# A change to a kernel

A Trainium2 kernel in raw Bass. Each change is traced through the code before it is run; then its result is given, and at the end why.

## The inputs

From the reference program:

~~~python
D_MODEL = 1024
BATCH = 1
SEQ = 1024
DEPTH = 1
DEC_BATCH = 1
DEC_SEQ = 32
PAST_LEN = 256
CHUNK = 64
Q_BLOCK = 128
EPS = 1e-6
DA_HEADS = 4
DA_DK = 64
DA_DV = 2 * DA_DK
DA_QK = DA_HEADS * 2 * DA_DK
DA_WIDTH = DA_HEADS * DA_DV
GLA_HEADS = 4
GLA_DK = 64
GLA_DV = 128
GLA_KW = GLA_HEADS * GLA_DK
GLA_VW = GLA_HEADS * GLA_DV
GLA_GATE_RANK = 16
GLA_TAU = 16.0
IN_SIZES = (DA_QK, DA_QK, DA_WIDTH, DA_WIDTH, GLA_KW, GLA_KW, GLA_VW, GLA_VW, GLA_GATE_RANK, 2 * D_MODEL)
D_IN = sum(IN_SIZES)
kernel_name = "hybrid_diffattn_gla_streaming_step"
_drawn_inputs = setup_inputs
def setup_inputs(seed: int = 0) -> dict:
    key = jax.random.key(seed)
    ks = jax.random.split(key, 20)
    f32 = jnp.float32
    nrm = lambda k, shape, s: (jax.random.normal(k, shape, f32) * s)
    return {
        "x_prompt": nrm(ks[0], (BATCH, SEQ, D_MODEL), 1.0),
        "x_sample": nrm(ks[1], (DEC_BATCH, DEC_SEQ, D_MODEL), 1.0),
        "cache_k": nrm(ks[2], (DEPTH, DEC_BATCH, PAST_LEN, DA_HEADS, 2, DA_DK), 1.0),
        "cache_v": nrm(ks[3], (DEPTH, DEC_BATCH, PAST_LEN, DA_HEADS, DA_DV), 1.0),
        "state_gla": nrm(ks[4], (DEPTH, DEC_BATCH, GLA_HEADS, GLA_DK, GLA_DV), 1.0),
        "norm_in_g": 1.0 + nrm(ks[5], (DEPTH, D_MODEL), 0.02),
        "w_in": nrm(ks[6], (DEPTH, D_MODEL, D_IN), D_MODEL ** -0.5),
        "w_alpha_up": nrm(ks[7], (DEPTH, GLA_GATE_RANK, GLA_KW), GLA_GATE_RANK ** -0.5),
        "b_alpha": nrm(ks[8], (DEPTH, GLA_KW), 0.1),
        "lambda_q1": nrm(ks[9], (DEPTH, DA_DK), 0.1),
        "lambda_k1": nrm(ks[10], (DEPTH, DA_DK), 0.1),
        "lambda_q2": nrm(ks[11], (DEPTH, DA_DK), 0.1),
        "lambda_k2": nrm(ks[12], (DEPTH, DA_DK), 0.1),
        "da_norm_g": 1.0 + nrm(ks[13], (DEPTH, DA_DV), 0.02),
        "gla_norm_g": 1.0 + nrm(ks[14], (DEPTH, GLA_DV), 0.02),
        "w_branch_a": nrm(ks[15], (DEPTH, DA_WIDTH, D_MODEL), DA_WIDTH ** -0.5),
        "w_branch_b": nrm(ks[16], (DEPTH, GLA_VW, D_MODEL), GLA_VW ** -0.5),
        "w_out": nrm(ks[17], (DEPTH, D_MODEL, D_MODEL), D_MODEL ** -0.5),
        "norm_final_g": 1.0 + nrm(ks[18], (D_MODEL,), 0.02),
    }
def setup_inputs(seed=0):
    import zlib
    import numpy as np
    out = dict(_drawn_inputs(seed))
    spreads = {}
    factors = {'lambda_q1': 31.112,
     'lambda_k1': 45.773,
     'lambda_k2': 31.752,
     'da_norm_g': 37.558,
     'gla_norm_g': 30.898,
     'norm_final_g': 8.416,
     'lambda_q2': 8.0}
    for name, (base, spread) in spreads.items():
        noise = np.random.default_rng([zlib.crc32(name.encode()), seed]).standard_normal(out[name].shape)
        drawn = base * np.exp(spread * noise) if base else spread * noise
        out[name] = __import__('jax').numpy.asarray(drawn.astype(out[name].dtype))
    for name, factor in factors.items():
        out[name] = (out[name] * factor).astype(out[name].dtype)
    return out
~~~

## The kernel

This version passes the check below. Parts that the changes do not touch are left out, as marked.

~~~python
from contextlib import ExitStack
import numpy as np
import concourse.bass as bass
from concourse import mybir
D = 1024
SEQ, DEC, PAST = 1024, 32, 256
T = SEQ + DEC
P = 128
KD_ = D // P
TT = SEQ // P
NTT = TT + 1
TH = T // 3
H = 4
DK, DV = 64, 128
GDK, GDV = 64, 128
RANK = 16
EPS = 1e-6
SCALE = DK ** -0.5
LAM_INIT = 0.8 - 0.6
NLEV = 7
NCO = 3
NFI = NLEV - NCO
MIDL = 4
KC = T + PAST
O_DQ, O_DK, O_DV, O_DG = 0, 512, 1024, 1536
O_GQ, O_GK, O_GV, O_GG = 2048, 2304, 2560, 3072
O_GA, O_MG = 3584, 3600
BIG = -1e30
DRAIN = (2, 3, 3, 2)
A_SPLITS = {0: 0, 1: 1, 3: 2, 6: 3, 8: 4, 10: 5, 11: 6, 13: 7, 15: 8, 17: 9, 19: 10}
LATE = [("b", 0), ("b", 1), ("b", 2), ("b", 3), ("a", 0), ("a", 1), ("o", 0), ("o", 1), ("a", 2), ("o", 2), ("o", 3), ("o", 4),
        ("a", 3), ("o", 5), ("o", 6), ("o", 7)]
STEPS = H * NTT
COLS = {"ga": O_GA, "gk": O_GK, "gq": O_GQ, "gv": O_GV, "gg": O_GG, "mg": O_MG,
        "dq": O_DQ, "dk": O_DK, "dv": O_DV, "dg": O_DG}
X_ORDER = """sq0 ms0 xn0 sq1 ms1 sq2 ms2 xn1 xn2 gain hi0 hi1 lo0 xt0,0 xt0,1 xt0,2 xt0,3 lo1 sq3 ms3 unit0,0,0
# ... lines 37 to 39 left out
XG = [range(3 * g, 3 * g + 3) for g in range(3)]
G_KEPT = 2 * 2 * 8 * P + NTT * 2 * GDV + 2 * T + 2 * P + 2 * NLEV * 64 + 3 * 2 * P + 2 * T + NTT * 2 * P + 2 * P + (NLEV + 2) * P + NLEV * 64 + 4 * GDV
REST = G_KEPT - (3 * T + KC + (NTT + 2) * DV + 3 * SEQ + 2 * TT * P + 3 * DV)
OSC = 2.0 ** -40
OCLAMP = 2.0 ** 60
LAM_BOUND = 2.0 ** 110
OINF = 2.0 ** 48
def ntok(i):
    return P if i < TT else DEC
def levels(n):
    return [l for l in range(NLEV) if (64 >> l) < n]
def groups(nt):
    return [range(b, min(b + 4, nt)) for b in range(0, nt, 4)]
def key_tiles(i):
    if i < TT:
        return [(P * k, P, k) for k in range(i + 1)]
    return [(0, DEC, TT), (DEC, P, TT + 1), (DEC + P, P, TT + 2)]
def cols_of(i):
    return (0, P * (i + 1)) if i < TT else (SEQ, DEC + PAST)
def phases():
    def heads(h):
        return [("dv", h), ("dq", h), ("dk", h), ("dg", h)]
    def mg(a, b):
        return [("mg", n) for n in range(a, b)]
# ... lines 64 to 71 left out
def projection_tiles():
    return [(k, i, COLS[k] + P * i) for part in phases().values() for k, i in part]
def unit_no(t, th):
    return 2 * th + t if t < 2 else 3 * t + th
def units_done(t):
    return unit_no(t, 2) + 1
# ... lines 78 to 81 left out
    def whole(kind, i):
        for th in range(3):
            unit(kind, i, th)
    def flush():
        while later:
            stages.append(later.pop(0))
# ... lines 88 to 121 left out
    def shares(units, weights):
        out, done = [], 0
        for n in range(len(weights)):
            upto = round(len(units) * sum(weights[:n + 1]) / sum(weights))
            out.append(units[done:upto])
            done = upto
        return out
# ... lines 129 to 175 left out
        def at_step(n):
            return divmod(n, NTT) if 0 <= n < STEPS else None
# ... lines 178 to 205 left out
    def load(s):
        return sum(w * len(key_tiles((s - n) % NTT)) for n, w in ((0, 2), (1, 1), (2, 2)))
# ... lines 208 to 239 left out
def branch_pieces():
    return [(h, 0, T, NTT) for h in range(H - 1)] + [(H - 1, TH * th, TH * (th + 1), -(-TH * (th + 1) // P)) for th in range(3)]
def hybrid_kernel(nc, a, o):
    F = mybir.dt.float32
    R = mybir.dt.float32r
    ALU = mybir.AluOpType
    ACT = mybir.ActivationFunctionType
    AX = mybir.AxisListType
    tiles = projection_tiles()
    stages = stage_list(tiles)
    NP_ = len(tiles)
    ft_tiles = [t for t, (k, _, _) in enumerate(tiles) if k not in ("ga", "gk", "gq", "dq", "dk")]
    ft_no = {t: n for n, t in enumerate(ft_tiles)}
    silu_no = {t: n for n, t in enumerate([t for t in ft_tiles if tiles[t][0] in ("gg", "dg")])}
    NFT = 2
# ... lines 255 to 277 left out
    def x_rows(i):
        return xp[0, P * i:P * (i + 1), :] if i < TT else xs[0, :, :]
    y_p, y_s, nk_p, nv_p, ng_p, nk_s, nv_s, ng_s = o
    tanh_dram = nc.dram_tensor("merge_tanh_scratch", (16, P, T), F, kind="Internal").ap()
    ob_dram = nc.dram_tensor("gla_branch_scratch", (P, H * T), F, kind="Internal").ap()
    ctx = ExitStack()
    with ctx:
        def sem(name):
            return ctx.enter_context(nc.semaphore(name))
        def keep(name, shape, dt=F):
            return ctx.enter_context(nc.sbuf_tensor(name, shape, dt))
# ... lines 289 to 298 left out
        FT = [keep(f"feature_stage{s}", [P, T]) for s in range(NFT)]
        inner = ExitStack()
        OAB = inner.enter_context(nc.sbuf_tensor("branch_out", [P, H, T], F))
        inner.close()
        BLA = keep("da_branch_lo", [P, H, T], R)
        stat = keep("stats", [P, 64])
        sm = keep("softmax_stats", [P, 4, 8])
        def region(build):
            inner = ExitStack()
            got = build(lambda name, shape, dt=F: inner.enter_context(nc.sbuf_tensor(name, shape, dt)))
            inner.close()
            return got
        def region_a(kind):
            inner = ExitStack()
            def al(name, shape, dt=R):
                return inner.enter_context(nc.sbuf_tensor(name, shape, dt))
            if kind == "x":
                got = (al("x_hi", [P, KD_, T]), al("x_lo", [P, KD_, T]))
            elif kind == "gla_branch":
                got = (al("mix_b", [P, KD_, T], F), al("gla_branch_hi", [P, H, T]), al("gla_branch_lo", [P, H, T]))
            else:
                got = (al("mixed_hi", [P, KD_, T]), al("w_out_hi1", [P, KD_, 512]), al("w_out_lo1", [P, KD_, 512]))
            return inner, got
# ... lines 322 to 329 left out
        g = region(lambda al: dict(
            E=[al(f"decays{s}", [P, 8, P]) for s in range(2)], QE=[al(f"q_decayed{s}", [P, 8, P]) for s in range(2)],
            GV=al("gla_v", [P, NTT, 2 * GDV]), GG=al("gla_gate", [P, 2, T]),
            KDT=[al(f"k_to_end{s}", [P, P]) for s in range(2)], ML=al("level_scores", [P, 2, NFI, 64]), KD=al("k_decayed_to_end", [P, P]), REST0=al("recurrent_pad0", [P, 2 * NCO * 64 - P]),
            KSQ=al("square_junk", [P, 2, GDV]), AT=al("gla_scores", [P, 2, P]), ON=al("gla_out", [P, 2, GDV]),
            GK=al("gla_k", [P, T]), GQ=al("gla_q", [P, T]), LA=al("log_alpha", [P, NTT, 2 * P]),
            LAH=al("log_alpha_hi", [P, P], R), LAL=al("log_alpha_lo", [P, P], R),
            GM=al("running_sums", [P, P], R), MK=al("level_masks", [P, NFI, 64]), CM=al("coarse_mask", [P, P]),
            BC=al("log_decay", [P, P]), REST=al("recurrent_pad", [P, NCO * 64 + (NLEV - 1) * P]),
            S=al("state", [P, 2, GDV]), SS=al("state_sample", [P, 2, GDV]),
            GAF=al("gate_rank", [2 * RANK, T]), GA=al("gate_rank_stacked", [6 * RANK, T], R),
            WUF=al("w_alpha", [6 * RANK, 2 * P]), WU=al("w_alpha_stacked", [6 * RANK, 2 * P], R),
            LW=al("log_alpha_work", [P, NTT * 2 * P])))
        def attention(al):
            low = dict(
                GATE=[al(f"da_gate{s}", [P, T]) for s in range(2)], Q1=al("da_q1", [P, T]), K1=al("da_k1", [P, KC]),
                V1=al("da_v1", [P, NTT + 2, DV]),
                P0=[al(f"probs0_{s}", [P, SEQ]) for s in range(2)], P1=al("probs1", [P, SEQ]),
                AT=[al(f"probsT{s}", [P, TT, P]) for s in range(2)],
                OS=al("da_out", [P, DV]), OC=al("da_out_scaled", [P, DV]), ONA=al("da_out_normed", [P, DV]))
            al("recurrent_rest", [P, REST - H * T])
            low["OBS"] = al("gla_branch_stage", [P, H, T])
            high = dict(
                Q0=al("da_q0", [P, T]), K0=al("da_k0", [P, KC]), V0=al("da_v0", [P, NTT + 2, DV]),
                CK=al("cache_k_stage", [P, 2, P]), MR=al("chunk_mask", [P, P + 64]), TM=al("tokens_stage", [P, NTT, P]))
            both = {**low, **high}
            return {**both, **{x: [both[x + "0"], both[x + "1"]] for x in "QKV"}}
        t_ = region(attention)
        GMF = g["LW"][:, 0:P]
        LW9 = g["LW"][:, :].rearrange("p (i f) -> p i f", i=NTT)
        def final_products(al):
            got = al("mixed_lo", [P, KD_, T], R), al("w_out_hi0", [P, KD_, 512], R)
            al("mix_pad", [P, TH])
            al("da_branch_pad", [P, G_KEPT - H * T - KD_ * T - KD_ * 512 - TH])
            got += (al("da_branch_hi", [P, H, T], R), al("w_out_lo0", [P, KD_, 512], R))
            al("gate_place", [P, 2 * P + P + 64 + NTT * P + T + KC + (NTT + 2) * DV - KD_ * 512])
            return got
        MXL, WOH0, BHA, WOL0 = region(final_products)
        WOH, WOL = (WOH0, WOH1), (WOL0, WOL1)
        MXS = BHA[:, :, :].rearrange("p h t -> p (h t)")[:, 0:KD_ * 2 * DEC].rearrange("p (k b t) -> p k b t", k=KD_, b=2)
        PJ = [ctx.enter_context(nc.psum_tensor(f"proj_bank{s}", [P, 512], F)) for s in range(2)]
        SC = ctx.enter_context(nc.psum_tensor("score_banks", [P, 4, 512], F))
        TB = [ctx.enter_context(nc.psum_tensor(f"turn_bank{b}", [P, 512], F)) for b in range(2)]
        s_gin = sem("norm_in_loaded")
        s_gaint = sem("norm_in_transposed")
        s_gain = sem("norm_in_gain_set")
        s_ident = sem("identity_loaded")
        s_const = sem("consts_loaded")
        s_half = sem("minus_half_set")
        s_dwork = sem("dve_chain")
        s_xload = [sem(f"x_rows_loaded{s}") for s in range(NTT)]
        s_xss = sem("x_sumsq")
        s_xms = sem("x_meansq")
        s_xrs = sem("x_rstd")
# ... lines 384 to 437 left out
        s_lam = sem("lambda_done")
        s_lame = sem("lambda_exp")
        s_obld = sem("gla_branch_loaded")
        s_bh = sem("gla_branch_hi")
        s_xldone = sem("x_lo_thirds_used")
        s_bl = sem("gla_branch_lo")
        s_ah = sem("da_branch_hi")
        s_al = sem("da_branch_lo")
        s_bunit = sem("gla_branch_product_done")
        s_bout = sem("gla_branch_product_out")
        s_tld = [sem(f"merge_tanh_loaded{s}") for s in range(3)]
        s_aunit = sem("da_branch_product_done")
        s_mixa = sem("mix_a")
        s_mix = sem("mix_done")
        s_mxh = sem("mixed_hi_written")
        s_mxl = sem("mixed_lo_written")
        s_mxs = sem("sample_stationary_set")
        s_gconst = sem("gla_consts_loaded")
        s_mrld = sem("chunk_mask_loaded")
        s_gfin = sem("final_gain_loaded")
        s_xres = [sem(f"residual_loaded{s}") for s in range(3)]
        s_y = sem("out_product_done")
        s_y2 = sem("residual_added")
        s_yss = sem("y_sumsq")
        s_yms = sem("y_meansq")
        s_yrs = sem("y_rstd")
        s_yo = sem("y_written")
        s_yst = [sem(f"y_stored{s}") for s in range(3)]
        block = ctx.enter_context(nc.Block())
        LATE_POOL = NP_ + 5
        NM = NP_ + KD_
        NW = NM + KD_
        pieces = branch_pieces()
        def filled(eng, st):
            eng.wait_ge(s_full[bank_of[st]], nth[st])
        def freed(eng, st):
            eng.wait_ge(s_free[bank_of[st]], nth[st])
        def psum3(bank, n, c):
            return bank[:, 0:n * c].rearrange("p (a b) -> p a b", a=n)
# ... lines 477 to 479 left out
        def store_y(sp, i):
            sp.wait_ge(s_yo, i + 1)
            dst = y_p[0, P * i:P * (i + 1), :] if i < TT else y_s[0, :, :]
            if i < TT:
                sp.dma_start(dst, OAB_rows[i % 3][0:ntok(i), :]).then_inc(s_yst[i % 3], 16)
                return
            for e in range(2):
                sp.wait_ge(s_yo, i + 1 + e)
                c = slice(512 * e, 512 * (e + 1))
                sp.dma_start(dst[:, c], OAB_rows[i % 3][0:ntok(i), c]).then_inc(s_yst[i % 3], 16)
        def raw_ready(eng, w):
            eng.wait_ge(s_raw[w % 2], sum(32 if NP_ <= v and LATE[v - NP_][0] != "o" else 16 for v in range(w % 2, w + 1, 2)))
        GAW = w_hi[0][:, :, :].rearrange("p k n -> p (k n)")[:, 0:KD_ * 4 * RANK].rearrange("p (k b n) -> p k b n", k=KD_, b=4)
        def halves(w):
            if w == 0:
                return GAW[:, :, 0, :], GAW[:, :, 1, :]
            kind, i = LATE[w - NP_] if w >= NP_ else ("in", w)
            if kind == "o":
                c = slice(P * (i % 4), P * (i % 4 + 1))
                return WOH[i // 4][:, :, c], WOL[i // 4][:, :, c]
            slot = i % 2 if kind == "in" else (NP_ + i) % 2
            return w_hi[slot][:, :, :], w_lo[slot][:, :, :]
# ... lines 502 to 518 left out
        def split_lo(w):
            dve_.wait_ge(s_whi, w + 1)
            nc.vector.tensor_tensor(halves(w)[1], raw[w % 2][:, :, 0:P if w else RANK], halves(w)[0].bitcast(F),
                                    ALU.subtract).then_inc(s_wlo, 1)
        def split_lo_late(w):
            pool_.wait_ge(s_whi, w + 1)
            if w == LATE_POOL:
                pool_.wait_ge(s_wlo, w)
            nc.gpsimd.tensor_tensor(halves(w)[1], raw[w % 2][:, :, :], halves(w)[0].bitcast(F),
                                    ALU.subtract).then_inc(s_wlo, 1)
        def tok(i):
            return slice(P * i, P * i + ntok(i))
        def second(ap, l, n):
            half = 64 >> l
            return ap.rearrange("p (b two w) -> p b two w", two=2, w=half)[:, 0:n // (2 * half), 1, :]
        act_, dve_, pool_ = nc.scalar, nc.vector, nc.gpsimd
        mg_slots = [ft_no[ft_at["mg", i]] % NFT for i in (14, 15)]
        gates = [t_["TM"][:, :, :].rearrange("p i f -> p (i f)")[:, 0:T], FT[mg_slots[0]][:, :], FT[mg_slots[1]][:, :]]
        def evac_parts(i, gr):
            if i < TT:
                return [(P, gr[0], gr[-1] + 1)]
            return [(DEC, 0, 1), (P, 1, 3)]
        @block.sync
        def _(sp):
# ... lines 543 to 559 left out
            def load_cache_v(h):
                sp.dma_start(t_["V"][h % 2][:, NTT:NTT + 2, :], a["cache_v"][0, 0, :, h, :]
                             .rearrange("(i p) d -> p i d", p=P)).then_inc(s_cvld, 16)
            def load_x(i):
                sp.dma_start(rows[i][0:ntok(i), :], x_rows(i)).then_inc(s_xload[i], 16)
            for i in range(3):
                load_x(i)
            sp.dma_start(ident[:, :], a["c_ident"]).then_inc(s_ident, 16)
            sp.dma_start(gin[0:KD_, 0:P], a["norm_in_g"].rearrange("l (k p) -> (l k) p", p=P)).then_inc(s_gin, 16)
            load_w(0)
# ... lines 570 to 576 left out
            sp.dma_start(norm_g[:, 1:2], a["gla_norm_g"].rearrange("l p -> p l")).then_inc(s_const, 16)
            sp.dma_start(GMF, a["c_running_sums"]).then_inc(s_gconst, 16)
            sp.dma_start(g["MK"][:, :, :], a["c_level_masks"]).then_inc(s_gconst, 16)
            sp.dma_start(g["CM"][:, :], a["c_coarse_mask"]).then_inc(s_gconst, 16)
            sp.wait_ge(s_gateset, 1)
            for r in (0, RANK, 2 * RANK, 4 * RANK):
# ... lines 583 to 585 left out
            for st in stages:
# ... lines 587 to 614 left out
                elif kind == "tokens" and st[2] == 2 and tiles[st[1]][0] != "gv":
# ... lines 616 to 621 left out
                    else:
                        dp_, ds_ = dp[0, 0, :, h, :].rearrange("(i p) d -> p i d", p=P), ds[0, 0, :, h, :]
                    rows_ = t_["TM"] if tk == "dk" else t_["V"][h % 2]
                    sp.dma_start(dp_, rows_[:, 0:TT, :]).then_inc(s_tmst, 16)
                    sp.dma_start(ds_, rows_[0:DEC, TT, :]).then_inc(s_tmst, 16)
                elif kind == "obload":
                    sp.wait_ge(s_obst, 16)
                    sp.dma_start(t_["OBS"][:, :, :].rearrange("p h t -> p (h t)"), ob_dram).then_inc(s_obld, 16)
                elif kind == "gate":
                    n = st[1]
                    if n == 0:
                        sp.wait_ge(s_tmst, 32 * 2 * H)
                        for s in range(NFT):
                            sp.wait_ge(s_mgst[s], 16 * (seen[s] - (s == mg_slots[1])))
                    elif n < 3:
                        sp.wait_ge(s_mgst[mg_slots[n - 1]], 16 * seen[mg_slots[n - 1]])
                    elif n <= KD_ + 2:
                        sp.wait_ge(s_bout, 3 * (n - 2))
                    else:
                        sp.wait_ge(s_mixa, 3 * (n - KD_ - 2))
                    sp.dma_start(gates[n % 3], tanh_dram[KD_ * (1 - n // KD_) + n % KD_, :, :]).then_inc(s_tld[n % 3], 16)
                elif kind == "cload":
                    h = st[1]
                    if h == 0:
                        sp.wait_ge(s_laset, 1)
                        sp.dma_start(t_["MR"][:, :], a["c_chunk_mask"]).then_inc(s_mrld, 16)
                    else:
                        filled(sp, ("cache", h - 1))
                    sp.dma_start(t_["CK"][:, :, :], a["cache_k"][0, 0, :, h, :, :]
                                 .rearrange("(i p) m d -> p i (m d)", p=P)).then_inc(s_ckld, 16)
                    if h == 0:
                        load_cache_v(0)
                elif kind == "vload":
                    h = st[1]
                    if h >= 2:
                        filled(sp, ("aV", h - 2, NTT - 1))
                    load_cache_v(h)
            sp.wait_ge(s_aunit, 3 * KD_)
            for i in range(2):
                sp.dma_start(OAB_rows[i][0:ntok(i), :], x_rows(i)).then_inc(s_xres[i], 16)
            sp.dma_start(G_bc, a["norm_final_g"].rearrange("(a n) -> a n", a=1)
                         .partition_broadcast(P)[:, 0, :]).then_inc(s_gfin, 16)
            for i in range(2, NTT):
                if i >= 3:
# ... lines 666 to 675 left out
        def _(act):
            def square_x(i):
                act.wait_ge(s_xload[i], 16)
                n = ntok(i)
                if i:
                    act.wait_ge(s_xss, i)
                nc.scalar.activation(FT[0][0:n, 0:D], rows[i][0:n, :], ACT.Square,
                                     accum_out=stat[0:n, i:i + 1]).then_inc(s_xss, 1)
            for st in stages:
# ... lines 685 to 689 left out
                elif kind == "xt":
                    q, k = st[1], st[2]
                    b = KD_ * q + k
                    cols = slice(P * XG[q][0], min(P * (XG[q][-1] + 1), T))
                    act.wait_ge(s_xt, b + 1)
                    if b == 0:
                        act.wait_ge(s_gain, 1)
                    nc.scalar.activation(XH[:, k, cols], SC[:, b % 4, 0:cols.stop - cols.start], ACT.Copy,
                                         scale=gain[:, k:k + 1]).then_inc(s_xh, 1)
                elif kind == "lam":
# ... lines 700 to 703 left out
                elif kind == "unit" and st[3] == 1:
                    t, th = st[1], st[2]
                    tk, i, _ = tiles[t]
                    u = unit_no(t, th)
                    cols = slice(TH * th, TH * (th + 1))
                    bank = PJ[u % 2][:, 0:TH]
                    if th == 0 and t in ft_no and ft_no[t] >= NFT:
# ... lines 711 to 745 left out
                elif kind == "gr":
                    th = st[1]
                    cols = slice(TH * th, TH * (th + 1))
                    if th == 0:
                        act.wait_ge(s_gateset, 1)
# ... lines 751 to 755 left out
                elif kind == "la":
                    LW = LW9
# ... lines 758 to 760 left out
                    act.wait_ge(s_gm, 1)
                    z8 = SC[:, :, :].rearrange("p b (i f) -> p (b i) f", f=2 * P)
                    nc.scalar.activation(LW[:, 0:TT, :], z8, ACT.Abs).then_inc(s_ab, 1)
                    nc.scalar.activation(LW[0:DEC, TT, :], turn[0:DEC, 0:2 * P], ACT.Abs).then_inc(s_ab, 1)
                elif kind == "la2":
                    LW = LW9
# ... lines 767 to 769 left out
                elif kind == "la3":
                    LW = LW9
# ... lines 772 to 793 left out
                elif kind == "gE":
# ... lines 795 to 797 left out
                    E = g["E"][k % 2]
# ... lines 799 to 840 left out
                elif kind == "aunit":
                    f, th = st[1], st[2]
                    v = 3 * f + th
                    act.wait_ge(s_mix, v + 1)
                    nc.scalar.activation(MXH[:, f, TH * th:TH * (th + 1)], SC[:, v % 4, 0:TH], ACT.Copy).then_inc(s_mxh, 1)
                elif kind == "cache":
                    h = st[1]
                    filled(act, st)
                    nc.scalar.activation(t_["K"][h % 2][:, T:KC], turn[:, 0:PAST], ACT.Copy).then_inc(free, 1)
                elif kind == "aS":
                    h, i = st[1], st[2]
# ... lines 852 to 938 left out
        def _(dve):
            chain = [0]
            def link(ins):
                chain[0] += 1
                ins.then_inc(s_dwork, 1)
                dve.wait_ge(s_dwork, chain[0])
# ... lines 945 to 951 left out
            def mean_square(i):
                n = ntok(i)
                dve.wait_ge(s_xss, i + 1)
                if i >= 2:
                    dve.wait_ge(s_xrs, i - 1)
                nc.vector.tensor_scalar(stat[0:n, 16 + i % 2:17 + i % 2], stat[0:n, i:i + 1], 1.0 / D, EPS,
                                        ALU.mult, ALU.add).then_inc(s_xms, 1)
            u_last = 3 * KD_
            def mixed_lo(v):
                f, th = divmod(v, 3)
                cols = slice(TH * th, TH * (th + 1))
                dve.wait_ge(s_mxh, v + 1)
                nc.vector.tensor_tensor(MXL[:, f, cols], SC[:, v % 4, 0:TH], MXH[:, f, cols].bitcast(F),
                                        ALU.subtract).then_inc(s_mxl, 1)
            for st in stages:
# ... lines 967 to 1009 left out
                elif kind == "la":
                    LA, LW = g["LA"], LW9
# ... lines 1012 to 1016 left out
                elif kind == "la3":
                    LA, LW = g["LA"], LW9
# ... lines 1019 to 1048 left out
                elif kind == "gE":
                    j, c = st[1], st[2]
                    k, n = NTT * j + c, ntok(c)
                    E = g["E"][k % 2]
# ... lines 1053 to 1061 left out
                    for p, (l0, l1) in enumerate(((levels(n)[0], MIDL), (MIDL, NLEV))):
# ... lines 1063 to 1065 left out
                        if p == 0:
                            nc.vector.tensor_copy(stat[:, 40 + k % 2:41 + k % 2], E[:, NLEV, n - 1:n])
                        link(nc.vector.tensor_tensor(g["QE"][k % 2][:, l0:lq, 0:n], E[:, l0:lq, 0:n],
                                                     q_now.broadcast_to([P, lq - l0, n]), ALU.mult))
                        nc.vector.tensor_tensor(E[:, l0:l1, 0:n], E[:, l0:l1, 0:n],
                                                k_now.broadcast_to([P, l1 - l0, n]), ALU.mult).then_inc(s_qk, 1)
                elif kind == "gL":
# ... lines 1073 to 1075 left out
                    L = slice(ls[0], NFI)
                    ML, AT = g["ML"], g["AT"]
                    dve.wait_ge(s_gdg, k + 1)
                    if k:
                        dve.wait_ge(s_gatt, k)
                    nc.vector.tensor_tensor(AT[0:n, :, 0:n], SC[0:n, 0:2, 0:n],
                                            g["CM"][0:n, 0:n].unsqueeze(1).broadcast_to([n, 2, n]),
                                            ALU.mult).then_inc(s_gdiag, 1)
                    dve.wait_ge(s_gl, k + 1)
                    for e in range(2 if n < P else 1):
                        if n < P:
                            link(nc.vector.tensor_tensor(
                                ML[0:n, e, L, 0:n // 2],
                                SC[0:n, 2 + e, 0:NFI * 64].rearrange("p (l t) -> p l t", l=NFI)[:, L, 0:n // 2],
                                g["MK"][0:n, L, 0:n // 2], ALU.mult))
                        else:
                            link(nc.vector.tensor_tensor(
                                ML[:, :, :, :].rearrange("p e l t -> p e (l t)"), SC[:, 2:4, 0:NFI * 64],
                                g["MK"][:, :, :].rearrange("p l t -> p (l t)").unsqueeze(1)
                                .broadcast_to([P, 2, NFI * 64]), ALU.mult))
                elif kind == "gA":
# ... lines 1097 to 1099 left out
                    ML, AT = g["ML"], g["AT"]
                    for l in ls:
# ... lines 1102 to 1105 left out
                        if l != ls[-1]:
                            link(last)
                    last.then_inc(s_gatt, 1)
                elif kind == "gO":
# ... lines 1110 to 1115 left out
                    S = g["S"] if c < TT else g["SS"]
                    bs = bank_of["gS", j, c]
                    for e in range(2):
                        r = slice(64 * e, 64 * e + 64)
                        up = TB[bs][r, GDV * e:GDV * (e + 1)]
                        if c == 0:
# ... lines 1122 to 1136 left out
                elif kind == "bsplit":
                    cols = slice(TH * st[1], TH * (st[1] + 1))
                    dve.wait_ge(s_bh, st[1] + 1)
                    nc.vector.tensor_tensor(BLB[:, :, cols], t_["OBS"][:, :, cols], BHB[:, :, cols].bitcast(F),
# ... lines 1141 to 1146 left out
                elif kind == "bunit":
                    f, th = st[1], st[2]
                    u = 3 * f + th
                    cols = slice(TH * th, TH * (th + 1))
                    dve.wait_ge(s_bunit, u + 1)
                    dve.wait_ge(s_tld[f % 3], 16 * (f // 3 + 1))
                    nc.vector.scalar_tensor_tensor(out=MB[:, f, cols], in0=gates[f % 3][:, cols], scalar=1.0, in1=PJ[u % 2][:, 0:TH],
                                                   op0=ALU.add, op1=ALU.mult).then_inc(s_bout, 1)
                elif kind == "aunit":
                    f, th = st[1], st[2]
                    v = 3 * f + th
                    cols = slice(TH * th, TH * (th + 1))
                    dve.wait_ge(s_aunit, v + 1)
                    if v == 0:
                        dve.wait_ge(s_tmst, 32 * 2 * H)
                    dve.wait_ge(s_tld[(KD_ + f) % 3], 16 * ((KD_ + f) // 3 + 1))
                    nc.vector.scalar_tensor_tensor(out=SC[:, v % 4, 0:TH], in0=gates[(KD_ + f) % 3][:, cols], scalar=1.0,
                                                   in1=SC[:, v % 4, 0:TH], op0=ALU.add, op1=ALU.mult).then_inc(s_mixa, 1)
                    dve.wait_ge(s_mixa, v + 1)
                    dve.wait_ge(s_bout, u_last)
                    nc.vector.tensor_tensor(SC[:, v % 4, 0:TH], SC[:, v % 4, 0:TH], MB[:, f, cols], ALU.add).then_inc(s_mix, 1)
                    if v:
                        mixed_lo(v - 1)
                elif kind == "aN":
                    h, i = st[1], st[2]
                    s, n = NTT * h + i, ntok(i)
                    dve.wait_ge(s_ors, s + 1)
                    if s:
                        h1, i1 = divmod(s - 1, NTT)
                        filled(dve, ("aO", h1, i1))
                    nc.vector.tensor_scalar(t_["ONA"][0:n, :], t_["OS"][0:n, :], stat[0:n, 61:62],
                                            stat[0:n, 60:61], ALU.mult, ALU.mult).then_inc(s_ona, 1)
                elif kind == "aS":
                    h, i = st[1], st[2]
                    s, n, nk = NTT * h + i, ntok(i), cols_of(i)[1]
                    mm = sm[0:n, s % 4, :]
                    for m in range(2):
                        dve.wait_ge(s_sc, 2 * s + m + 1)
                        link(nc.vector.reduce_max(mm[:, m:m + 1],
                                                  SC[0:n, 2 * m:2 * m + 2, :].rearrange("p b c -> p (b c)")[:, 0:nk],
                                                  axis=AX.X))
                        nc.vector.tensor_scalar(mm[:, 2 + m:3 + m], mm[:, m:m + 1], -SCALE, None,
                                                ALU.mult).then_inc(s_nb, 1)
                elif kind == "aC":
                    h, i = st[1], st[2]
                    s, n, nk = NTT * h + i, ntok(i), cols_of(i)[1]
                    mm = sm[0:n, s % 4, :]
                    dve.wait_ge(s_ex, 2 * (s + 1))
                    link(nc.vector.reciprocal(mm[:, 6:8], mm[:, 4:6]))
                    link(nc.vector.tensor_scalar(mm[:, 7:8], mm[:, 7:8], mm[:, 4:5], lam[0:n, 5:6],
                                                 ALU.mult, ALU.mult))
                    a0 = t_["P0"][s % 2][0:n, 0:nk]
                    nc.vector.scalar_tensor_tensor(out=a0, in0=t_["P1"][0:n, 0:nk], scalar=mm[:, 7:8],
                                                   in1=a0, op0=ALU.mult, op1=ALU.add).then_inc(s_a, 1)
                elif kind == "aV":
                    h, i = st[1], st[2]
                    s, n = NTT * h + i, ntok(i)
                    filled(dve, st)
                    if s:
                        dve.wait_ge(s_ona, s)
                        dve.wait_ge(s_oss, s)
                    nc.vector.tensor_scalar(t_["OS"][0:n, :], turn[0:n, 0:DV], sm[0:n, s % 4, 6:7], None,
                                            ALU.mult).then_inc(free, 1)
                    freed(dve, st)
                    link(nc.vector.tensor_scalar(t_["OC"][0:n, :], t_["OS"][0:n, :], OSC, OCLAMP, ALU.mult, ALU.min))
                    nc.vector.tensor_scalar(t_["OC"][0:n, :], t_["OC"][0:n, :], -OCLAMP, None,
                                            ALU.max).then_inc(s_oc, 1)
                elif kind == "aQ":
                    h, i = st[1], st[2]
                    s, n = NTT * h + i, ntok(i)
                    dve.wait_ge(s_oss, s + 1)
                    link(nc.vector.tensor_scalar(stat[0:n, 60:61], stat[0:n, 58:59], OINF, OSC, ALU.is_lt, ALU.mult))
                    nc.vector.tensor_scalar(stat[0:n, 59:60], stat[0:n, 58:59], 1.0 / DV, EPS * OSC * OSC,
                                            ALU.mult, ALU.add).then_inc(s_oms, 1)
                elif kind == "aO":
# ... lines 1222 to 1229 left out
            def final(i):
                n = ntok(i)
                dve.wait_ge(s_yrs, i + 1)
                width = D if i < TT else 512
                for c0 in range(0, D, width):
                    r = OAB_rows[i % 3][0:n, c0:c0 + width]
                    nc.vector.scalar_tensor_tensor(out=r, in0=r, scalar=stat[0:n, 34:35], in1=G_bc[0:n, c0:c0 + width],
                                                   op0=ALU.mult, op1=ALU.mult).then_inc(s_yo, 1)
# ... lines 1238 to 1241 left out
            for i in range(NTT):
                n = ntok(i)
                dve.wait_ge(s_xres[i % 3], 16 * (i // 3 + 1))
                for e in range(2):
# ... lines 1246 to 1248 left out
                    if i == TT:
                        link(nc.vector.scalar_tensor_tensor(out=r, in0=SC[n:2 * n, y % 4, :], scalar=0.5, in1=r,
                                                            op0=ALU.mult, op1=ALU.add))
                    nc.vector.scalar_tensor_tensor(out=r, in0=SC[0:n, y % 4, :], scalar=0.5, in1=r,
                                                   op0=ALU.mult, op1=ALU.add).then_inc(s_y2, 1)
                if i:
# ... lines 1255 to 1260 left out
        def _(pe):
            def three(out, wh, wl, xh, xl, first, last):
                nc.tensor.matmul(out, wh, xh, start=first, stop=False)
                nc.tensor.matmul(out, wh, xl, start=False, stop=False)
                return nc.tensor.matmul(out, wl, xh, start=False, stop=last)
            for st in stages:
                kind = st[0]
                b = bank_of.get(st, 0)
                turn, full, free = TB[b], s_full[b], s_free[b]
                def take():
                    if nth[st] > 1:
                        pe.wait_ge(free, nth[st] - 1)
# ... lines 1273 to 1276 left out
                elif kind == "xt":
# ... lines 1278 to 1282 left out
                    for e, i in enumerate(XG[q]):
                        n = ntok(i)
                        last = nc.tensor.transpose(SC[:, b % 4, P * e:P * e + n], rows[i][0:n, P * k:P * (k + 1)],
                                                   ident[0:n, 0:n])
                    last.then_inc(s_xt, 1)
                elif kind == "ulo":
# ... lines 1289 to 1293 left out
                    for k in range(KD_):
                        last = nc.tensor.matmul(PJ[u % 2][:, 0:TH], w_hi[t % 2][:, k, :], XL[:, k, TH * th:TH * (th + 1)],
                                                start=k == 0, stop=False)
                    last.then_inc(s_xldone, 1)
                elif kind == "unit":
                    t, th = st[1], st[2]
                    u = unit_no(t, th)
                    cols = slice(TH * th, TH * (th + 1))
                    bank = PJ[u % 2][:, 0:TH]
                    if st[3] == 0:
# ... lines 1304 to 1354 left out
                elif kind in ("rank", "la"):
# ... lines 1356 to 1362 left out
                    for i in XG[st[1] if kind == "rank" else 2]:
                        out = SC[:, i // 2, 2 * P * (i % 2):2 * P * (i % 2 + 1)] if i < TT else turn[0:DEC, 0:2 * P]
                        last = nc.tensor.matmul(out, g["GA"][:, tok(i)], g["WU"][:, :], start=True, stop=True)
                    if kind == "la":
                        last.then_inc(full, 1)
# ... lines 1368 to 1370 left out
                    x = t_["K"][tiles[t][1] % 2] if tiles[t][0] == "dk" else FT[ft_no[t] % NFT]
# ... lines 1372 to 1375 left out
                elif kind == "gE":
# ... lines 1377 to 1381 left out
                    take()
                    nc.tensor.matmul(turn[:, 0:n], g["LAH"][0:n, :], g["GM"][0:n, 0:n], start=True, stop=False)
                    nc.tensor.matmul(turn[:, 0:n], g["LAL"][0:n, :], g["GM"][0:n, 0:n], start=False, stop=True).then_inc(full, 1)
                elif kind == "gK":
                    k, n = NTT * st[1] + st[2], ntok(st[2])
# ... lines 1387 to 1389 left out
                elif kind == "gL":
# ... lines 1391 to 1398 left out
                    for k0, k1 in keys:
                        for e in range(2):
                            r = slice(64 * e, 64 * e + 64)
                            last = nc.tensor.matmul(SC[k0:k1, e, 0:n], g["GK"][r, P * c + k0:P * c + k1], g["GQ"][r, tok(c)],
                                                    start=True, stop=True)
                    for l in levels(n):
                        w = 64 >> l
                        for k0 in range(0, n if l < NCO else 0, 2 * w):
                            for e in range(2):
                                r = slice(64 * e, 64 * e + 64)
                                last = nc.tensor.matmul(SC[k0:k0 + w, e, k0 + w:k0 + 2 * w], g["E"][k % 2][r, l, k0:k0 + w],
                                                        g["QE"][k % 2][r, l, k0 + w:k0 + 2 * w], start=True, stop=True)
                    last.then_inc(s_gdg, 1)
                    if k:
                        pe.wait_ge(s_gatt, k)
                    for l in levels(n):
                        for k0, k1 in keys if l >= NCO else ():
                            for e in range(2):
                                r = slice(64 * e, 64 * e + 64)
                                last = nc.tensor.matmul(SC[k0:k1, 2 + e, 64 * (l - NCO):64 * (l - NCO) + n // 2],
                                                        g["E"][k % 2][r, l, k0:k1],
                                                        second(g["QE"][k % 2][r, l, :], l, n), start=True, stop=True)
                    last.then_inc(s_gl, 1)
                elif kind == "gO":
# ... lines 1423 to 1426 left out
                    S = g["S"] if c < TT else g["SS"]
# ... lines 1428 to 1431 left out
                    if c:
                        nc.tensor.matmul(turn[0:n, 0:2 * GDV], g["QE"][k % 2][:, 7, 0:n],
                                         S[:, :, :].rearrange("p e v -> p (e v)"), start=True, stop=False)
                    for e in range(2):
                        last = nc.tensor.matmul(turn[0:n, GDV * e:GDV * (e + 1)], g["AT"][0:n, e, 0:n],
# ... lines 1437 to 1439 left out
                elif kind == "gS":
# ... lines 1441 to 1444 left out
                    for e in range(2):
                        last = nc.tensor.matmul(turn[64 * e:64 * e + 64, GDV * e:GDV * (e + 1)],
                                                g["KDT"][k % 2][0:n, 64 * e:64 * e + 64],
                                                g["GV"][0:n, c, GDV * e:GDV * (e + 1)], start=True, stop=True)
                    last.then_inc(full, 1)
                elif kind == "gT":
# ... lines 1451 to 1454 left out
                    for e in range(2):
                        last = nc.tensor.transpose(turn[:, n * e:n * (e + 1)], g["ON"][0:n, e, :], ident[0:n, 0:n])
                    last.then_inc(full, 1)
                elif kind == "cache":
                    h = st[1]
                    pe.wait_ge(s_ckld, 16 * (h + 1))
                    take()
                    for e in range(2):
                        last = nc.tensor.transpose(turn[:, P * e:P * (e + 1)], t_["CK"][:, e, :], ident[:, :])
                    last.then_inc(full, 1)
                elif kind == "aS":
                    h, i = st[1], st[2]
                    s, n = NTT * h + i, ntok(i)
                    c0, nk = cols_of(i)
                    if i == 0:
                        pe.wait_ge(s_uout, units_done(ft_at["dk", h]))
                    if i == TT:
                        freed(pe, ("cache", h))
                    if not s:
                        pe.wait_ge(s_mrld, 16)
                    nb = -(-nk // 512)
                    for b in range(nb):
                        w = min(512, nk - 512 * b)
                        cc = slice(c0 + 512 * b, c0 + 512 * b + w)
                        masked = i < TT and b == nb - 1
                        done = [None, None]
                        for m in range(2):
                            r = slice(64 * m, 64 * m + 64)
                            if s and b == 0:
                                pe.wait_ge(s_ex, 2 * s - 1 + m)
                            done[m] = nc.tensor.matmul(SC[0:n, 2 * m + b, 0:w], t_["Q"][h % 2][r, tok(i)],
                                                       t_["K"][h % 2][r, cc], start=True, stop=not masked)
                        for m in range(2) if masked else ():
                            r = slice(64 * m, 64 * m + 64)
                            done[m] = nc.tensor.matmul(SC[0:n, 2 * m + b, w - 64:w], t_["MR"][r, 0:P],
                                                       t_["MR"][r, P:P + 64], start=False, stop=True)
                    for m in range(2):
                        done[m].then_inc(s_sc, 1)
                elif kind == "aX":
                    h, i, q = st[1], st[2], st[3]
                    s, n = NTT * h + i, ntok(i)
                    kt = key_tiles(i)
                    gr = groups(len(kt))[q]
                    pe.wait_ge(s_a, s + 1)
                    take()
                    for e in gr:
                        c0, w, _ = kt[e]
                        last = nc.tensor.transpose(psum3(turn, 4, P)[0:w, e - gr[0], 0:n],
                                                   t_["P0"][s % 2][0:n, c0:c0 + w], ident[0:n, 0:n])
                    last.then_inc(full, 1)
                elif kind == "aV":
                    h, i = st[1], st[2]
                    s, n = NTT * h + i, ntok(i)
                    kt = key_tiles(i)
# ... lines 1509 to 1515 left out
                    for e, (_, w, vt) in enumerate(kt):
                        last = nc.tensor.matmul(turn[0:n, 0:DV], t_["AT"][s % 2][0:w, e, 0:n], t_["V"][h % 2][0:w, vt, :],
                                                start=e == 0, stop=e == len(kt) - 1)
                    last.then_inc(full, 1)
# ... lines 1520 to 1525 left out
            for i in range(NTT):
                n = ntok(i)
                for e in range(2):
# ... lines 1529 to 1537 left out
                    for k in range(KD_):
                        pe.wait_ge(s_mxl, 3 * k + 1 + min((P * i + n - 1) // TH, 2))
                        if i == TT:
                            both = MXS[:, k, :, :].rearrange("p b t -> p (b t)")
                            out = SC[0:2 * n, y % 4, :]
                            nc.tensor.matmul(out, both, WOH[e][:, k, :], start=k == 0, stop=False)
                            last = nc.tensor.matmul(out, both, WOL[e][:, k, :], start=False, stop=k == KD_ - 1)
                            continue
                        last = three(SC[0:n, y % 4, :], MXH[:, k, tok(i)], MXL[:, k, tok(i)],
                                     WOH[e][:, k, :], WOL[e][:, k, :], k == 0, k == KD_ - 1)
                    last.then_inc(s_y, 1)
_INS = ["x_prompt", "x_sample", "cache_k", "cache_v", "state_gla", "norm_in_g", "w_in", "w_alpha_up", "b_alpha",
        "lambda_q1", "lambda_k1", "lambda_q2", "lambda_k2", "da_norm_g", "gla_norm_g",
        "w_branch_a", "w_branch_b", "w_out", "norm_final_g"]
_OUTS = [(1, SEQ, D), (1, DEC, D), (1, 1, SEQ, H, 2, DK), (1, 1, SEQ, H, DV), (1, 1, H, GDK, GDV),
         (1, 1, DEC, H, 2, DK), (1, 1, DEC, H, DV), (1, 1, H, GDK, GDV)]
def constants():
    s, t = np.arange(P)[:, None], np.arange(P)[None, :]
    sums = (s <= t).astype(np.float32)
    masks = np.zeros((P, NFI, 64), np.float32)
    coarse = np.eye(P, dtype=np.float32)
    for l in range(NLEV):
        half = 64 >> l
        if l < NCO:
            coarse[(s // (2 * half) == t // (2 * half)) & (s % (2 * half) < half) & (t % (2 * half) >= half)] = 1.0
        else:
            c = np.arange(64)[None, :]
            masks[:, l - NCO, :] = (s // (2 * half) == c // half) & (s % (2 * half) < half)
    chunk = np.zeros((P, P + 64), np.float32)
    for r in (0, 64):
        chunk[r, 0:64] = 1.0
        chunk[r, P:] = BIG
    return {"c_ident": np.eye(P, dtype=np.float32), "c_running_sums": sums, "c_level_masks": masks, "c_coarse_mask": coarse, "c_chunk_mask": chunk}
def kernel(**inputs):
    import concourse.bacc as _bacc
    from concourse.bass_utils import run_bass_kernel_spmd as _run
    nc = _bacc.Bacc("TRN2", target_bir_lowering=False, num_devices=1)
    arrays, aps = {}, {}
    for name, arr in [(n, np.ascontiguousarray(inputs[n])) for n in _INS] + list(constants().items()):
        arrays[f"in_{name}"] = arr
        aps[name] = nc.dram_tensor(f"in_{name}", arr.shape, mybir.dt.from_np(arr.dtype), kind="ExternalInput").ap()
    outs = [nc.dram_tensor(f"out_{i}", s, mybir.dt.float32, kind="ExternalOutput").ap() for i, s in enumerate(_OUTS)]
    hybrid_kernel(nc, aps, outs)
    r = _run(nc, [arrays], core_ids=[0])
    return tuple(r.results[0][f"out_{i}"] for i in range(len(_OUTS)))
~~~

## The check

Each version is built for the chip and then run in the instruction-level simulator with its race detector on. The run must end, and the outputs must be finite and agree with the reference within bounds. A version can fail by a data race, a semaphore race, a deadlock, NaN or inf, wrong values, a read of memory that it has not written, or a refusal by the build. The simulator fills memory that was never written with NaN and refuses most reads of bytes that still belong to an earlier tile.

## Change 1, to the kernel above

~~~diff
--- before.py
+++ after.py
@@ -351,7 +351,7 @@
             low["OBS"] = al("gla_branch_stage", [P, H, T])
             high = dict(
                 Q0=al("da_q0", [P, T]), K0=al("da_k0", [P, KC]), V0=al("da_v0", [P, NTT + 2, DV]),
-                CK=al("cache_k_stage", [P, 2, P]), MR=al("chunk_mask", [P, P + 64]), TM=al("tokens_stage", [P, NTT, P]))
+                CK=al("cache_k_stage", [P, 2, P]), PAD=al("tokens_pad", [P, P + 64]), TM=al("tokens_stage", [P, NTT, P]))
             both = {**low, **high}
             return {**both, **{x: [both[x + "0"], both[x + "1"]] for x in "QKV"}}
         t_ = region(attention)
@@ -453,7 +453,6 @@
         s_mxl = sem("mixed_lo_written")
         s_mxs = sem("sample_stationary_set")
         s_gconst = sem("gla_consts_loaded")
-        s_mrld = sem("chunk_mask_loaded")
         s_gfin = sem("final_gain_loaded")
         s_xres = [sem(f"residual_loaded{s}") for s in range(3)]
         s_y = sem("out_product_done")
@@ -644,7 +643,6 @@
                     h = st[1]
                     if h == 0:
                         sp.wait_ge(s_laset, 1)
-                        sp.dma_start(t_["MR"][:, :], a["c_chunk_mask"]).then_inc(s_mrld, 16)
                     else:
                         filled(sp, ("cache", h - 1))
                     sp.dma_start(t_["CK"][:, :, :], a["cache_k"][0, 0, :, h, :, :]
@@ -1182,6 +1180,9 @@
                     mm = sm[0:n, s % 4, :]
                     for m in range(2):
                         dve.wait_ge(s_sc, 2 * s + m + 1)
+                        if i < TT:
+                            w = nk - 64
+                            link(nc.vector.memset(SC[0:64, 2 * m + w // 512, w % 512:w % 512 + 64], BIG))
                         link(nc.vector.reduce_max(mm[:, m:m + 1],
                                                   SC[0:n, 2 * m:2 * m + 2, :].rearrange("p b c -> p (b c)")[:, 0:nk],
                                                   axis=AX.X))
@@ -1470,24 +1471,17 @@
                         pe.wait_ge(s_uout, units_done(ft_at["dk", h]))
                     if i == TT:
                         freed(pe, ("cache", h))
-                    if not s:
-                        pe.wait_ge(s_mrld, 16)
                     nb = -(-nk // 512)
                     for b in range(nb):
                         w = min(512, nk - 512 * b)
                         cc = slice(c0 + 512 * b, c0 + 512 * b + w)
-                        masked = i < TT and b == nb - 1
                         done = [None, None]
                         for m in range(2):
                             r = slice(64 * m, 64 * m + 64)
                             if s and b == 0:
                                 pe.wait_ge(s_ex, 2 * s - 1 + m)
                             done[m] = nc.tensor.matmul(SC[0:n, 2 * m + b, 0:w], t_["Q"][h % 2][r, tok(i)],
-                                                       t_["K"][h % 2][r, cc], start=True, stop=not masked)
-                        for m in range(2) if masked else ():
-                            r = slice(64 * m, 64 * m + 64)
-                            done[m] = nc.tensor.matmul(SC[0:n, 2 * m + b, w - 64:w], t_["MR"][r, 0:P],
-                                                       t_["MR"][r, P:P + 64], start=False, stop=True)
+                                                       t_["K"][h % 2][r, cc], start=True, stop=True)
                     for m in range(2):
                         done[m].then_inc(s_sc, 1)
                 elif kind == "aX":
@@ -1563,11 +1557,7 @@
         else:
             c = np.arange(64)[None, :]
             masks[:, l - NCO, :] = (s // (2 * half) == c // half) & (s % (2 * half) < half)
-    chunk = np.zeros((P, P + 64), np.float32)
-    for r in (0, 64):
-        chunk[r, 0:64] = 1.0
-        chunk[r, P:] = BIG
-    return {"c_ident": np.eye(P, dtype=np.float32), "c_running_sums": sums, "c_level_masks": masks, "c_coarse_mask": coarse, "c_chunk_mask": chunk}
+    return {"c_ident": np.eye(P, dtype=np.float32), "c_running_sums": sums, "c_level_masks": masks, "c_coarse_mask": coarse}
 def kernel(**inputs):
     import concourse.bacc as _bacc
     from concourse.bass_utils import run_bass_kernel_spmd as _run
~~~

### Trace

1. Hunks in order.
   - `attention`: `MR` `[P, P + 64]` becomes `PAD`, same shape and place, before `TM`.
   - Semaphores: `s_mrld` is removed.
   - SP `cload`: the DMA of `c_chunk_mask` is removed; `sp.wait_ge(s_laset, 1)` stays.
   - DVE `aS`: for `i < TT`, a linked `memset` of `SC[0:64, 2 * m + w // 512, w % 512:w % 512 + 64]` to `BIG` before `reduce_max`.
   - PE `aS`: the `s_mrld` wait and the two mask matmuls go; the score matmuls become `stop=True`.
   - `constants`: `c_chunk_mask` is removed.

2. Layout. `PAD` takes P + 64 = 192 fp32 per partition, as `MR` did, so `TM` keeps its address and `gate_place` in `final_products`, which counts `P + 64`, still matches. No byte total changes. Nothing printed reads `PAD`, and an unread region needs no writer; `recurrent_rest` is another unused filler of this kind.

3. Names left behind. In the printed lines `t_["MR"]` occurs in the SP load and the PE mask matmuls, `s_mrld` in its declaration, that load and the PE wait, and `c_chunk_mask` in the load and in `constants`. All are removed. The host builds `aps` from whatever `constants()` returns, so a missing entry is harmless. Left-out lines cannot be checked for a further use.

4. Old mask. The stationary `MR[r, 0:P]` holds 1.0 in columns 0 to 63 of its first row and zeros elsewhere; the moving `MR[r, P:P + 64]` holds `BIG` in that row. The product adds -1e30 to output partitions 0..63 of columns `w - 64:w` in the last bank and 0 to partitions 64..127. The masked rectangle is thus 64 rows by the last 64 columns of the `nk` used.

5. New mask indices, with nk = 128(i + 1) and w = nk - 64.
   - i = 0: w = 64, bank 2m, columns 64..127.
   - i = 3: nk = 512, w = 448, bank 2m, columns 448..511, ending at the bank edge.
   - i = 4: nk = 640, w = 576, bank 2m + 1, columns 64..127.
   - i = 7: nk = 1024, w = 960, bank 2m + 1, columns 448..511.
   - i = 8 (sample): no memset, and formerly `masked` was false too.

   Since w is 64 modulo 128, the run never crosses a bank. The old bank was `nb - 1`: 0 for i up to 3 and 1 from i = 4, as now. Rectangles agree.

6. Values. Does overwriting differ from adding? A finite score plus -1e30 rounds to about -1e30 in fp32, since the scores are tiny beside its spacing. Rows 0..63 keep at least 64 unmasked columns even at i = 0, so the maximum is a real score. The exponential of a score near -1e30 · 0.125 minus that maximum is zero in both versions. No infinity arises.

7. Legality. The memset is a VectorE write to PSUM. The Trainium skill's PSUM page allows VectorE writes of 4-byte dtypes, and `SC` is declared `F`. Partitions 0..63 come from dim 0, and the free run is 64 contiguous words. It has no SBUF inputs, so the two-input quadrant hazard does not concern it.

8. Written bits. A VectorE write neither sets nor clears them. Does a later matmul accumulate onto `BIG`? The next writer of these banks in attention is `matmul(..., start=True, stop=True)`, which clears and overwrites. Each score bank now has one single-matmul group per step, so no accumulation depends on bits after the memset. The banks of m = 0 and m = 1 are separate. Later `aunit` products are outside the change, and VectorE already writes into `SC` there.

9. PE to DVE. `done[m]` is the matmul of the last b. DVE passes `dve.wait_ge(s_sc, 2 * s + m + 1)`.
   - s = 0, m = 0: value 1, raised by the m = 0 matmul of bank 0. Only the m = 1 matmul, on bank 2, can still run while DVE clears bank 0.
   - s = 4: PE order is banks 0, 2, 1, 3. `done[0]` is bank 1, and the TensorE page states that matmuls complete in program order, so banks 0 and 1 are finished at 2·4 + 1 = 9. DVE touches bank 1 while PE may write bank 3.
   - m = 1 needs 10, after bank 3.

   The removed mask matmuls formerly carried the increments; the final score matmul now carries each, so counts stay at two per step. No bank pair collides.

10. DVE to DVE. Does `reduce_max` see the memset? `link` increments `s_dwork` on the memset and waits for `chain[0]`, so the read is behind completion rather than mere issue. The added links raise the Python count and the semaphore together by 2 per prompt step, and later links use the updated value.

11. DVE to ACT. The activation in `aS` is left out. Its bias is produced by the `tensor_scalar` that raises `s_nb`; that instruction follows the linked `reduce_max`, which follows the linked memset. An ACT reader that waits for this bias therefore comes after the mask too. While ACT reads banks 0 and 1 for m = 0, DVE clears banks 2 or 3. For the next step's m = 0, DVE needs `s_sc` from matmuls behind ACT's earlier exp.

12. Reuse of the banks. PE at step s waits `s_ex >= 2 * s - 1 + m` before bank 0 or 2: for s = 1, values 1 and 2; for s = 35, the last, 69 and 70. The m-th exp of step s - 1 has that number, and it follows the memset through `s_nb`. Thus matmul, memset, max, exp and next matmul form one chain.

13. The deleted wait. `s_mrld` also gave PE, at s = 0, an order after SP's `s_laset` wait. Was something else leaning on it? The s = 0 matmul reads Q and K, for which `pe.wait_ge(s_uout, units_done(ft_at["dk", h]))` remains. It writes `SC`, last used by the recurrence in `gL`. `s_laset`, going by its name and its place before the loads over recurrent space, concerns log-alpha, which `gE` consumes ahead of `gL`; it could not have covered DVE's later `gL` reads of `SC`. PE reaches `gO`, which reads `AT`, finished only with `s_gatt`, after those reads. Its exact wait is left out and the change leaves it alone. The `CK` load keeps its own `s_laset` wait and `s_ckld`.

14. Progress. The SP stage loses one DMA and PE loses the only printed wait on it; no wait remains for an increment that vanished. The added DVE waits are on its own completing instructions, so no cycle appears.

15. Weighing. No fault was found. The riskiest new access is the DVE write into a score bank between the PE product and the ACT exp. It is closed in front by `dve.wait_ge(s_sc, 2 * s + m + 1)`, behind by the `link` chain into `s_nb`, and against reuse by `pe.wait_ge(s_ex, 2 * s - 1 + m)`. The remaining doubt is the left-out code around the first attention step. The forecast is a pass.

Verdict before the run: it passes the check (chance of passing: 91 in 100).

### Result

The version passed the check. It also gave the right result on a Trainium2 chip.

## Why change 1 passed

A near version read memory that it had not written, or went out of bounds:

~~~text
RuntimeError: Attempt to read data for sbuf tensor tokens_stage (id: 93) accessed memory that's potentially conflicting with
  - w_out_lo0 (line 308, 
~~~

From that version to this one:

~~~diff
--- before.py
+++ after.py
@@ -352,5 +352,5 @@
             high = dict(
                 Q0=al("da_q0", [P, T]), K0=al("da_k0", [P, KC]), V0=al("da_v0", [P, NTT + 2, DV]),
-                CK=al("cache_k_stage", [P, 2, P]), TM=al("tokens_stage", [P, NTT, P]))
+                CK=al("cache_k_stage", [P, 2, P]), PAD=al("tokens_pad", [P, P + 64]), TM=al("tokens_stage", [P, NTT, P]))
             both = {**low, **high}
             return {**both, **{x: [both[x + "0"], both[x + "1"]] for x in "QKV"}}
@@ -363,5 +363,5 @@
             al("da_branch_pad", [P, G_KEPT - H * T - KD_ * T - KD_ * 512 - TH])
             got += (al("da_branch_hi", [P, H, T], R), al("w_out_lo0", [P, KD_, 512], R))
-            al("gate_place", [P, 2 * P + NTT * P + T + KC + (NTT + 2) * DV - KD_ * 512])
+            al("gate_place", [P, 2 * P + P + 64 + NTT * P + T + KC + (NTT + 2) * DV - KD_ * 512])
             return got
         MXL, WOH0, BHA, WOL0 = region(final_products)
~~~

The most fragile place is the layout, not the new mask. By the printed allocations, `high` in `attention` begins `G_KEPT` words into the region. `w_out_lo0` in `final_products` begins at the same offset, after `mixed_lo` through `da_branch_hi`, and takes 8 · 512 = 4096 words.

Counted from there, Q0, K0, V0 and CK take 1056 + 1312 + 1408 + 256 = 4032 words. With `PAD=al("tokens_pad", [P, P + 64])`, 192 words, `TM` starts at 4224, 128 words past the end of `w_out_lo0`. `gate_place` keeps its `P + 64` and still ends level with `TM`, at 5376.

The near version dropped the filler and that term, so `TM` began at 4032 and shared 64 words per partition with `w_out_lo0`: columns 448..511 of k = 7, inside the slice of `("o", 3)`. The printed part of its message names `tokens_stage` and `w_out_lo0`. The reader is likely the gate use, since `gates[0]` is the first `T` words of `TM`; the printed part of the message names no instruction. The rule, from the check and the message, is that most reads of bytes that still belong to another tensor are refused.

The mask itself is ordered by `s_sc`, the `link` chain and PE's `s_ex` wait.

The trace in hindsight. The forecast was right. Step 2 decided it: `PAD` has the shape of `MR`, "so `TM` keeps its address". It stopped there, without adding up that the filler holds `TM` above the 4096 words of `w_out_lo0`; step 15 then named the PSUM write as the riskiest access, so the pass was reached without the danger the near run shows.



Steps 11 and 13 rested on left-out lines: the activation that takes the bias in ACT's `aS`, and what `s_laset` and the wait before `gO` cover. Step 3's doubt about further uses of `MR` is settled by the pass, as is the race doubt for the simulated run. The separate chip run gave right results.

To carry over. When a buffer is removed from a region that other layouts overlay, recompute the offset of each later buffer against every overlaid tensor; a filler that nothing reads can be what keeps two live tensors apart.
